# A change to a kernel

A Trainium2 kernel in Tile. Each change is traced through the code before it is run; then its result is given, and at the end why.

## The inputs

From the reference program:

~~~python
D_MODEL = 2048
BATCH = 1
SEQ = 256
DEPTH = 1
CHUNK = 64
N_MEM = 256
D_MIX = D_MODEL
DN_HEAD_DIM = 128
DN_HEADS = (D_MIX // 2) // DN_HEAD_DIM
DN_WIDTH = DN_HEADS * DN_HEAD_DIM
DN_CONV = 4
MLA_NOPE = 128
MLA_ROPE = 64
MLA_V = 128
MLA_HEADS = (D_MIX - DN_WIDTH) // MLA_V
MLA_Q_RANK = 512
MLA_KV_RANK = 256
ROPE_BASE = 10000.0
Q_BLOCK = 128
XA_HEADS = 4
XA_HEAD_DIM = D_MODEL // XA_HEADS
D_FF = ((8 * D_MODEL // 3 + 255) // 256) * 256
FFN_CONV = 3
EPS = 1e-6
kernel_name = "hybrid_deltanet_mla_memxattn_convffn"
~~~

The reference program's inputs, by name, type and shape:

~~~text
x: float32 [1, 256, 2048]
mem: float32 [1, 256, 2048]
positions: int32 [1, 256]
norm_mix: float32 [1, 2048]
w_in: float32 [1, 2048, 4944]
dn_conv: float32 [1, 4, 3072]
dn_a_log: float32 [1, 8]
dn_dt_bias: float32 [1, 8]
dn_out_norm: float32 [1, 128]
mla_q_norm: float32 [1, 512]
mla_w_qb: float32 [1, 512, 1536]
mla_kv_norm: float32 [1, 256]
mla_w_kvb: float32 [1, 256, 2048]
w_out: float32 [1, 2048, 2048]
mem_norm: float32 [2048]
norm_xattn: float32 [1, 2048]
xa_wq: float32 [1, 2048, 2048]
xa_wk: float32 [1, 2048, 2048]
xa_wv: float32 [1, 2048, 2048]
xa_wo: float32 [1, 2048, 2048]
norm_ffn: float32 [1, 2048]
ffn_w_up: float32 [1, 2048, 11264]
ffn_conv: float32 [1, 3, 11264]
ffn_conv_bias: float32 [1, 11264]
ffn_w_down: float32 [1, 5632, 2048]
norm_final: float32 [2048]
~~~

## The kernel

This version passes the check below. Parts that the changes do not touch are left out, as marked.

~~~python
import math
from contextlib import ExitStack
import numpy as np
import concourse.bass as bass
import concourse.tile as tile
from concourse import mybir
F32 = mybir.dt.float32
F32R = mybir.dt.float32r
I32 = mybir.dt.int32
AF = mybir.ActivationFunctionType
ALU = mybir.AluOpType
AX = mybir.AxisListType
PSUM = bass.MemoryType.PSUM
P = 128
T = 256
D = 2048
KC = D // P
DFF = 5632
NF = DFF // P
NH = 8
EPS = 1e-6
NEG = -1e30
LEVELS = (2, 4, 8, 16, 32, 64)
_c = 0
def _take(n):
    global _c
    r = _c
    _c += n
    return r
C_MIX, C_XA, C_FFN, C_FIN, C_MEM = (_take(KC) for _ in range(5))
C_QN, C_KVN = _take(4), _take(2)
C_DNC = _take(24 * 4)
C_FC = _take(88 * 3)
C_FB = _take(88)
C_ON = _take(1)
C_AL, C_DT = _take(1), _take(1)
NSM = _c
# ... lines 38 to 46 stand in the diff
    const = ctx.enter_context(tc.tile_pool(name="const", bufs=1))
    wpool = ctx.enter_context(tc.tile_pool(name="wpool", bufs=4))
    small = ctx.enter_context(tc.tile_pool(name="small", bufs=2))
    abpool = ctx.enter_context(tc.tile_pool(name="abpool", bufs=4))
    pg = ctx.enter_context(tc.tile_pool(name="pg", bufs=3, space=PSUM))
# ... lines 52 to 72 stand in the diff
    def gemm_block(w, nb, x):
        ps = psg()
        for hf in range(2):
            wh, wl = load_w(w[2 * nb + hf])
            for j in range(8):
                k = 8 * hf + j
                kstep(ps, wh[:, j * P:(j + 1) * P], wl[:, j * P:(j + 1) * P], x(k), k == 0, k == KC - 1)
        return ps
    def halves(ps, out):
        t = small.tile([P, T], F32, name="half", tag="half", bufs=3)
        S.copy(t, ps[:, T:2 * T])
        V.tensor_add(out, ps[:, 0:T], t)
    def split(hi, lo, src):
        S.copy(hi, src)
        V.tensor_sub(lo, src, hi.bitcast(F32))
    def split_gain(dst, src, g):
        S.activation(dst[:, 0:T], src, AF.Identity, scale=g)
        V.scalar_tensor_tensor(dst[:, T:2 * T], src, g, dst[:, 0:T].bitcast(F32), ALU.mult, ALU.subtract)
    def accum_sq(acc, src, first):
        if first:
            S.activation(acc, src, AF.Square)
# ... lines 94 to 104 stand in the diff
        ps = psa()
        PE.matmul(ps[:, :T], ones, ssq_acc, start=True, stop=True)
        r = small.tile([P, T], F32, name=nm, tag="rstd", bufs=2)
        S.activation(r, ps[:, :T], AF.Sqrt, scale=1.0 / n, bias=eps)
        V.reciprocal(r, r)
        return r
    u = hl_tile("u")
    with ExitStack() as ph:
        p1 = ph.enter_context(tc.tile_pool(name="p1", bufs=1))
        co = p1.tile([P, NCO], F32, name="co")
        tri = co[:, K_U:K_U + P]
# ... lines 116 to 181 stand in the diff
            nn = mp.tile([P, T], F32, name="nn", tag="m1k", bufs=4)
            cos = mp.tile([P, T], F32, name="cos")
            sin = mp.tile([P, T], F32, name="sin")
            V.tensor_copy(ang, posi)
            V.tensor_scalar(ang, ang, co[:, K_INV:K_INV + 1], None, ALU.mult)
            MAGIC = 1.5 * 2.0 ** 23
            V.tensor_scalar(nn, ang, 1.0 / (2 * math.pi), None, ALU.mult)
            V.tensor_scalar(nn, nn, MAGIC, None, ALU.add)
            V.tensor_scalar(nn, nn, MAGIC, None, ALU.subtract)
            c1 = 6.28125
            c2 = float(np.float32(np.round((2 * math.pi - c1) * 2 ** 20) / 2 ** 20))
            c3 = 2 * math.pi - c1 - c2
            for cc in (c1, c2, c3):
                V.scalar_tensor_tensor(ang, nn, -cc, ang, ALU.mult, ALU.add)
            V.tensor_scalar(ang, ang, 3.1415925, -3.1415925, ALU.min, ALU.max)
            S.activation(sin, ang, AF.Sin)
# ... lines 198 to 205 stand in the diff
            for i in range(4):
                in_block(i, ql[:, i])
# ... lines 208 to 217 stand in the diff
            kpe = mp.tile([P, T], F32, name="kpe")
            def rope(x1, x2, o1, o2, n):
                t = mp.tile([P, T], F32, name="rt", tag="m1k", bufs=4)
                V.tensor_mul(o1[:n], x1[:n], cos[:n])
                V.tensor_mul(t[:n], x2[:n], sin[:n])
                V.tensor_sub(o1[:n], o1[:n], t[:n])
                V.tensor_mul(o2[:n], x2[:n], cos[:n])
                V.tensor_mul(t[:n], x1[:n], sin[:n])
                V.tensor_add(o2[:n], o2[:n], t[:n])
            k1 = mp.tile([P, T], F32, name="k1", tag="ro", bufs=2)
            k2 = mp.tile([P, T], F32, name="k2", tag="ro", bufs=2)
# ... lines 229 to 232 left out
            rb, ra = slice(64, 72), slice(96, 104)
            S.activation(ex[rb], ex[rb], AF.Sigmoid)
            V.tensor_scalar(ex[ra], ex[ra], sm[ra, C_DT:C_DT + 1], None, ALU.add)
            sp = mp.tile([P, T], F32, name="sp", tag="m1k", bufs=4)
            ea = mp.tile([P, 1], F32, name="ea")
            S.activation(sp[ra], ex[ra], AF.Abs)
            S.activation(sp[ra], sp[ra], AF.Exp, scale=-1.0)
            S.activation(sp[ra], sp[ra], AF.Ln, bias=1.0)
            S.activation(ea[ra], sm[ra, C_AL:C_AL + 1], AF.Exp)
            V.scalar_tensor_tensor(ex[ra], ex[ra], 0.0, sp[ra], ALU.max, ALU.add)
            V.tensor_scalar(ex[ra], ex[ra], ea[ra], -1.0, ALU.mult, ALU.mult)
            ps = psa()
# ... lines 245 to 253 stand in the diff
                wh, wl = load_w(a["w_mla"][4 + i])
                for n in range(2):
                    ps = psg()
                    for k in range(4):
                        kstep(ps, wh[:, sl(4 * n + k)], wl[:, sl(4 * n + k)], qlh[:, k], k == 0, k == 3)
                    halves(ps, outs[n])
            for i in range(2):
                x1 = mp.tile([P, T], F32, name="qx1", tag="m1k", bufs=4)
                x2 = mp.tile([P, T], F32, name="qx2", tag="m1k", bufs=4)
                q_tile(i, (x1, x2))
                o1 = mp.tile([P, T], F32, name="o1", tag="ro", bufs=2)
                o2 = mp.tile([P, T], F32, name="o2", tag="ro", bufs=2)
                rope(x1, x2, o1, o2, P)
                for r in range(4):
                    h = 4 * i + r
                    b = 64 * (h % 2)
                    nc.gpsimd.dma_start(qpe[b:b + 32, h // 2, :], o1[32 * r:32 * r + 32])
                    nc.gpsimd.dma_start(qpe[b + 32:b + 64, h // 2, :], o2[32 * r:32 * r + 32])
            SC = float((P + 64) ** -0.5)
# ... lines 273 to 285 stand in the diff
                                 accum_out=st[:, 2 + i:3 + i])
# ... lines 287 to 304 stand in the diff
                    for k in range(2):
                        kstep(ps, wh[:, sl(2 * n + k)], wl[:, sl(2 * n + k)], clh[:, k], k == 0, k == 1)
                    halves(ps, kn[:, n])
                wh, wl = load_w(a["w_mla"][2 + i])
                for t in range(2):
                    ps = psg()
                    for k in range(2):
                        xh, xl = clh[:, k, sl(t)], clh[:, k, T + t * P:T + (t + 1) * P]
                        wk = slice(k * 512, (k + 1) * 512)
                        PE.matmul(ps, xh, wh[:, wk], start=(k == 0), stop=False)
                        PE.matmul(ps, xh, wl[:, wk], start=False, stop=False)
                        PE.matmul(ps, xl, wh[:, wk], start=False, stop=(k == 1))
                    S.copy(vm[:, t], ps)
                for j in range(2):
                    qn = mp.tile([P, 2, T], F32, name="qn", bufs=2)
# ... lines 320 to 328 stand in the diff
        def mm4(ps, lhs, rhs, start=True, stop=True, skip=False):
            for h in range(4):
# ... lines 331 to 453 stand in the diff
        for c in range(8):
            mt = mpl.tile([P, 2, T], F32, name="mt", bufs=2)
            nc.sync.dma_start(mt, a["mem"][:, 2 * c:2 * c + 2, :])
            for j in range(2):
                k = 2 * c + j
                split_gain(mh(k), mt[:, j], sm[:, C_MEM + k:C_MEM + k + 1])
                accum_sq(macc, mt[:, j], k == 0)
        rsm = rstd_row(macc, D, "rsm")
        ps = psa()
        for t in range(2):
            PE.matmul(ps[:, t:t + 1], macc[:, t * P:(t + 1) * P], ones[:, 0:1], start=True, stop=True)
        rmc = small.tile([P, 2], F32, name="rmc")
        S.activation(rmc, ps[:, 0:2], AF.Sqrt, scale=1.0 / D, bias=eps)
# ... lines 467 to 474 stand in the diff
            split_gain(xq(n), hT[:, n], sm[:, C_XA + n:C_XA + n + 1])
            accum_sq(xacc, hT[:, n], n == 0)
        kT = xp.tile([P, KC, T], F32, name="kT")
        vv = xp.tile([P, 2, D], F32, name="vv")
        def normed(ps, r, dst):
            halves(ps, dst)
            V.tensor_mul(dst, dst, r)
        for n in range(KC):
            normed(gemm_block(a["xa_wk"], n, mh), rsm, kT[:, n])
        for n in range(4):
            pss = [psg(), psg()]
            for c in range(8):
                wh, wl = load_w(a["xa_wv"][8 * n + c])
                for j in range(2):
                    k = 2 * c + j
                    wk = slice(j * 512, (j + 1) * 512)
                    for t in range(2):
                        xh, xl = mh(k)[:, t * P:(t + 1) * P], mh(k)[:, T + t * P:T + (t + 1) * P]
                        PE.matmul(pss[t], xh, wh[:, wk], start=(k == 0), stop=False)
                        PE.matmul(pss[t], xh, wl[:, wk], start=False, stop=False)
                        PE.matmul(pss[t], xl, wh[:, wk], start=False, stop=(k == KC - 1))
            for t in range(2):
# ... lines 497 to 508 stand in the diff
            split(kh[:, :, 0:T], kh[:, :, T:2 * T], kT[:, 4 * h:4 * h + 4])
            vh = xp.tile([P, 2, 2, 512], F32R, name="vh", bufs=1)
            split(vh[:, :, 0], vh[:, :, 1], vv[:, :, h * 512:(h + 1) * 512])
            pT = xp.tile([P, 2, 512], F32R, name="pTx", bufs=1)
            tp = [psa(), psa()]
            for t in range(2):
                ps = psa()
# ... lines 516 to 522 stand in the diff
                V.tensor_scalar(st[:, 0:1], st[:, 0:1], XS, None, ALU.mult)
                S.activation(s, s, AF.Exp, bias=st[:, 0:1], scale=XS, accum_out=st[:, 1:2])
                V.reciprocal(st[:, 1:2], st[:, 1:2])
                V.tensor_scalar(s, s, st[:, 1:2], None, ALU.mult)
                for m in range(2):
                    PE.transpose(tp[m][:, t * P:(t + 1) * P], s[:, m * P:(m + 1) * P], idn)
            for m in range(2):
                split(pT[:, m, 0:T], pT[:, m, T:2 * T], tp[m][:, 0:T])
            for i in range(4):
                ps = psa()
# ... lines 533 to 539 stand in the diff
            add_res(gemm_block(a["xa_wo"], n, xo), n)
        fx = hl_tile("fx")
        facc = small.tile([P, T], F32, name="facc", tag="acc", bufs=2)
        for n in range(KC):
            split_gain(fx(n), hT[:, n], sm[:, C_FFN + n:C_FFN + n + 1])
            accum_sq(facc, hT[:, n], n == 0)
# ... lines 546 to 552 stand in the diff
        for b in ub:
            V.memset(b[:, 0:2], 0.0)
        for f in range(NF):
            ys = []
            for w in range(2):
                ps = gemm_block(a["w_up"], 2 * f + w, fx)
# ... lines 559 to 565 stand in the diff
                for j in (1, 2):
                    V.scalar_tensor_tensor(y, b[:, j:j + T], sm[:, cw + j:cw + j + 1], y, ALU.mult, ALU.add)
                if w == 0:
                    S.activation(y, y, AF.Silu)
                ys.append(y)
            V.tensor_mul(ys[0], ys[0], ys[1])
            split(gk(f)[:, 0:T], gk(f)[:, T:2 * T], ys[0])
        oacc = small.tile([P, T], F32, name="oacc", tag="acc", bufs=2)
        for n in range(KC):
            ps = psg()
            for c in range(6):
                nk = 8 if c < 5 else 4
                o = n * NF * P + c * 1024
                wh, wl = load_w(a["w_down"][n, :, c * 1024:c * 1024 + nk * P], nk * P)
                for j in range(nk):
                    k = 8 * c + j
                    kstep(ps, wh[:, j * P:(j + 1) * P], wl[:, j * P:(j + 1) * P], gk(k), k == 0, k == NF - 1)
            add_res(ps, n)
            accum_sq(oacc, hT[:, n], n == 0)
        rso = rstd_row(oacc, D, "rso")
        for n in range(KC):
            V.scalar_tensor_tensor(hT[:, n], hT[:, n], sm[:, C_FIN + n:C_FIN + n + 1], rso, ALU.mult, ALU.mult)
            if n % 4 == 3:
                nc.sync.dma_start(a["out"][:, n - 3:n + 1, :], hT[:, n - 3:n + 1])
def _feat(v):
    return v.reshape(-1, P).T
def _blocks(w):
    k, n = w.shape
    return np.ascontiguousarray(w.reshape(k // P, P, n // P, P).transpose(2, 1, 0, 3)).reshape(n // P, P, k)
def _halves(w):
# ... lines 596 to 602 stand in the diff
    c[:, K_ID:K_ID + P] = np.eye(P)
    c[:, K_ONE:K_ONE + P] = 1.0
    c[:, K_ET:K_ET + P] = np.where(up, 0.0, NEG)
    def lv(s):
        r, q = i[:, None], i[None, :]
        return (r // (2 * s) == q // (2 * s)) & (r % (2 * s) >= s) & (q % (2 * s) < s)
    c[:, K_M1:K_M1 + P] = -lv(1).T.astype(np.float32)
    for n, s in enumerate(LEVELS):
        c[:, K_LV + n * P:K_LV + (n + 1) * P] = lv(s)
    m = np.zeros((P, 3 * P), np.float32)
    q, k = i[:, None] // 64, np.arange(T)[None, :] // 64
    m[:, 0:P] = np.where(k[:, :P] <= q, 0.0, NEG)
    m[:, P:] = np.where(k <= q + 2, 0.0, NEG)
    c[:, K_MLA:K_MLA + 3 * P] = m
    inv = np.float32(10000.0) ** (-np.arange(0, 64, 2, dtype=np.float32) / np.float32(64))
    c[:, K_INV] = np.tile(inv.astype(np.float32), 4)
    return c
def _layout(i):
    f = {k: np.asarray(v) for k, v in i.items()}
    r = {}
    for n in ("x", "mem"):
        r[n] = np.ascontiguousarray(f[n][0].T.reshape(KC, P, T).transpose(1, 0, 2))
    r["pos"] = np.ascontiguousarray(f["positions"].reshape(T))
    r["co"] = _consts()
    sm = np.zeros((P, NSM), np.float32)
    for c, n in ((C_MIX, "norm_mix"), (C_XA, "norm_xattn"), (C_FFN, "norm_ffn"), (C_FIN, "norm_final"),
                 (C_MEM, "mem_norm"), (C_QN, "mla_q_norm"), (C_KVN, "mla_kv_norm"), (C_FB, "ffn_conv_bias"),
                 (C_ON, "dn_out_norm")):
        v = _feat(f[n].reshape(-1))
        sm[:, c:c + v.shape[1]] = v
    sm[:, C_DNC:C_DNC + 96] = f["dn_conv"][0].T.reshape(24, P, 4).transpose(1, 0, 2).reshape(P, 96)
    sm[:, C_FC:C_FC + 264] = f["ffn_conv"][0].T.reshape(88, P, 3).transpose(1, 0, 2).reshape(P, 264)
    sm[96:104, C_AL] = f["dn_a_log"][0]
    sm[96:104, C_DT] = f["dn_dt_bias"][0]
    r["sm"] = sm
    w = f["w_in"][0]
    z = np.zeros((D, 24), np.float32)
    q, k, v, zz = (w[:, j * 1024:(j + 1) * 1024] for j in range(4))
    cols = [w[:, 4112:4624], w[:, 4624:4880], w[:, 4880:4944], w[:, 4096:4104], z, w[:, 4104:4112], z]
    for h in range(NH):
# ... lines 643 to 647 left out
    kb = _blocks(np.ascontiguousarray(kvb[:, :, 0]).reshape(256, 1024))
    tiles = [kb[4 * j:4 * j + 4].transpose(1, 0, 2).reshape(P, 1024) for j in range(2)]
# ... lines 650 to 682 left out
~~~

## The check

Each version is built for the chip and then run in the instruction-level simulator with its race detector on. The run must end, and the outputs must be finite and agree with the reference within bounds. A version can fail by a data race, a semaphore race, a deadlock, NaN or inf, wrong values, a read of memory that it has not written, or a refusal by the build. The simulator fills memory that was never written with NaN and refuses most reads of bytes that still belong to an earlier tile. Tile gives a tile its slot at its first write; tiles of one tag take their slots in the order in which the code first writes them, while other ready work may be reordered; a deadlock over slots is found when the kernel is built.

## Change 1, to the kernel above

~~~diff
--- before.py
+++ after.py
@@ -38,9 +38,10 @@
 _c = 0
 K_ID, K_ONE, K_U, K_ET, K_M1 = (_take(P) for _ in range(5))
 K_LV = _take(P * len(LEVELS))
-K_MLA = _take(3 * P)
 K_INV = _take(1)
 NCO = _c
+K_MLA = _take(3 * P)
+NCA = _c
 def trunk(ctx, tc, a):
     nc = tc.nc
     V, S, PE = nc.vector, nc.scalar, nc.tensor
@@ -52,21 +53,29 @@
     pa = ctx.enter_context(tc.tile_pool(name="pa", bufs=5, space=PSUM))
     def psg():
         return pg.tile([P, 512], F32, name="psg", tag="psg")
-    def psa():
-        return pa.tile([P, 512], F32, name="psa", tag="psa")
-    def hl_half(nm):
-        return abpool.tile([P, 8, 512], F32R, name=nm, tag="hl")
-    def hl_tile(nm):
-        ts = [hl_half(nm + "0"), hl_half(nm + "1")]
+    def psa(tag="a"):
+        return pa.tile([P, 512], F32, name="ps" + tag, tag=tag, bufs=1 if tag == "c" else 2)
+    def hl_half(nm, pool=abpool):
+        return pool.tile([P, 8, 512], F32R, name=nm, tag="hl")
+    def hl_tile(nm, pool=abpool):
+        ts = [hl_half(nm + "0"), hl_half(nm + "1", pool)]
         return lambda k: ts[k // 8][:, k % 8]
-    def load_w(src, n=1024):
-        raw = wpool.tile([P, 1024], F32, name="raw", tag="raw")
-        nc.sync.dma_start(raw[:, :n], src)
+    def split_w(raw, n, pieces=1):
         wh = wpool.tile([P, 1024], F32R, name="wh", tag="wh")
         wl = wpool.tile([P, 1024], F32R, name="wl", tag="wl")
-        S.copy(wh[:, :n], raw[:, :n])
-        V.tensor_sub(wl[:, :n], raw[:, :n], wh[:, :n].bitcast(F32))
+        m = n // pieces
+        for i in range(pieces):
+            c = slice(i * m, (i + 1) * m)
+            S.copy(wh[:, c], raw[:, c])
+            V.tensor_sub(wl[:, c], raw[:, c], wh[:, c].bitcast(F32))
         return wh, wl
+    def load_w(src, n=1024, pieces=1):
+        raw = wpool.tile([P, 1024], F32, name="raw", tag="raw")
+        m = n // pieces
+        for i in range(pieces):
+            c = slice(i * m, (i + 1) * m)
+            nc.sync.dma_start(raw[:, c], src[:, c])
+        return split_w(raw, n, pieces)
     def kstep(ps, wh, wl, xh2, first, last):
         PE.matmul(ps[:, 0:512], wh, xh2, start=first, stop=last, skip_group_check=True)
         PE.matmul(ps[:, 0:256], wl, xh2[:, 0:256], start=False, stop=last, skip_group_check=True)
@@ -94,11 +103,11 @@
         else:
             sq = small.tile([P, T], F32, name="sq", tag="sq")
             S.activation(sq, src, AF.Square)
-            V.tensor_add(acc, acc, sq)
+            nc.gpsimd.tensor_add(acc, acc, sq)
     cg = const.tile([P, 2 * P], F32, name="cg")
     sm = const.tile([P, NSM], F32, name="sm")
     eps = const.tile([P, 1], F32, name="eps")
-    lnq = const.tile([P, 1], F32, name="lnq")
+    epq = const.tile([P, 1], F32, name="epq")
     ones = cg[:, K_ONE:K_ONE + P]
     idn = cg[:, K_ID:K_ID + P]
     def rstd_row(ssq_acc, n, nm):
@@ -116,66 +125,75 @@
         def bc(c0, n):
             return co[:, c0:c0 + P].unsqueeze(1).to_broadcast([P, n, P])
         acc = small.tile([P, T], F32, name="acc", tag="acc", bufs=2)
-        xpool = tc.tile_pool(name="xpool", bufs=2)
-        xpl = xpool.__enter__()
-        for c in range(4):
-            xt = xpl.tile([P, 4, T], F32, name="xt", tag="xt", bufs=2)
-            nc.sync.dma_start(xt, a["x"][:, 4 * c:4 * c + 4, :])
-            if c == 0:
-                nc.sync.dma_start(sm, a["sm"])
-                V.memset(eps, EPS)
-                V.memset(lnq, math.log(P ** -0.5))
-            for j in range(4):
-                k = 4 * c + j
-                split_gain(u(k), xt[:, j], sm[:, C_MIX + k:C_MIX + k + 1])
-            for j in range(4):
-                accum_sq(acc, xt[:, j], c == 0 and j == 0)
-        nc.sync.dma_start(cg, a["co"][:, 0:2 * P])
-        nc.sync.dma_start(co, a["co"])
-        rs0 = rstd_row(acc, D, "rs0")
-        xpool.__exit__(None, None, None)
+        V.memset(eps, EPS)
+        V.memset(epq, P * EPS * EPS)
+        with tc.tile_pool(name="xpool", bufs=1) as xpl:
+            xt = xpl.tile([P, KC, T], F32, name="xt")
+            nc.sync.dma_start(sm[:, 0:KC], a["sm"][:, 0:KC])
+            raw0 = wpool.tile([P, 1024], F32, name="raw", tag="raw")
+            for c in range(4):
+                nc.sync.dma_start(raw0[:, c * 256:(c + 1) * 256], a["w_in"][0][:, c * 256:(c + 1) * 256])
+                nc.sync.dma_start(xt[:, 2 * c:2 * c + 2], a["x"][:, 2 * c:2 * c + 2, :])
+            w0 = [split_w(raw0, 1024, 4)]
+            nc.sync.dma_start(xt[:, 8:12], a["x"][:, 8:12, :])
+            w0.append(load_w(a["w_in"][1], pieces=2))
+            nc.sync.dma_start(xt[:, 12:16], a["x"][:, 12:16, :])
+            for k in range(KC):
+                split_gain(u(k), xt[:, k], sm[:, C_MIX + k:C_MIX + k + 1])
+            ps0 = psg()
+            for k in range(KC):
+                wh, wl = w0[k // 8]
+                j = k % 8
+                kstep(ps0, wh[:, j * P:(j + 1) * P], wl[:, j * P:(j + 1) * P], u(k), k == 0, k == KC - 1)
+            ps1 = gemm_block(a["w_in"], 1, u)
+            nc.sync.dma_start(cg, a["co"][:, 0:2 * P])
+            nc.sync.dma_start(sm[:, KC:NSM], a["sm"][:, KC:NSM])
+            nc.sync.dma_start(co, a["co"][:, 0:NCO])
+            for k in range(KC):
+                accum_sq(acc, xt[:, k], k == 0)
+            rs0 = rstd_row(acc, D, "rs0")
         def in_block(nb, out):
-            ps = gemm_block(a["w_in"], nb, u)
-            halves(ps, out)
+            halves((ps0, ps1)[nb] if nb < 2 else gemm_block(a["w_in"], nb, u), out)
             V.tensor_mul(out, out, rs0)
-        def rsq_row(src_chunks, n, nm, bias=None):
-            ps = psa()
-            m = len(src_chunks)
-            for i, s in enumerate(src_chunks):
-                sq = small.tile([P, T], F32, name="sq", tag="sq")
-                S.activation(sq, s, AF.Square)
-                PE.matmul(ps[:, :T], ones, sq, start=(i == 0), stop=(i == m - 1))
-            r = p1.tile([P, T], F32, name=nm, tag="rsq", bufs=2)
-            S.activation(r, ps[:, :T], AF.Ln, scale=1.0 / n, bias=eps)
-            if bias is None:
-                S.activation(r, r, AF.Exp, scale=-0.5)
-            else:
-                S.activation(r, r, AF.Exp, scale=-0.5, bias=bias)
-            return r
         ex = p1.tile([P, T], F32, name="ex")
         gbT = p1.tile([P, 2, P], F32, name="gbT")
         cbuf = [p1.tile([P, T + 3], F32, name=f"cbuf{i}") for i in range(2)]
         for b in cbuf:
             V.memset(b[:, 0:3], 0.0)
-        qkvT = {}
+        qkv, lkn = {}, {}
         cnt = [0]
-        def dn_qkv(hd, w):
-            nb = 7 + hd * 3 + w
-            cb = cbuf[cnt[0] % 2]
-            cnt[0] += 1
-            in_block(nb, cb[:, 3:3 + T])
-            t = p1.tile([P, T], F32, name=f"qkv{w}", tag=f"qkv{w}", bufs=NH)
-            ch = C_DNC + (w * NH + hd) * 4
-            S.activation(t, cb[:, 0:T], AF.Copy, scale=sm[:, ch:ch + 1])
-            for j in range(1, 4):
-                V.scalar_tensor_tensor(t, cb[:, j:j + T], sm[:, ch + j:ch + j + 1], t, ALU.mult, ALU.add)
-            S.activation(t, t, AF.Silu)
-            if w < 2:
-                r = rsq_row([t], 1.0, "rqk", bias=lnq if w == 0 else None)
-                V.tensor_mul(t, t, r)
-            qkvT[hd, w] = t
+        def dn_qkv(g):
+            for w in range(3):
+                t = p1.tile([P, 4, T], F32, name=f"qkv{w}", bufs=2)
+                qkv[g, w] = t
+                for i in range(4):
+                    hd = 4 * g + i
+                    cb = cbuf[cnt[0] % 2]
+                    cnt[0] += 1
+                    in_block(7 + hd * 3 + w, cb[:, 3:3 + T])
+                    ch = C_DNC + (w * NH + hd) * 4
+                    S.activation(t[:, i], cb[:, 0:T], AF.Copy, scale=sm[:, ch:ch + 1])
+                    for j in range(1, 4):
+                        V.scalar_tensor_tensor(t[:, i], cb[:, j:j + T], sm[:, ch + j:ch + j + 1], t[:, i],
+                                               ALU.mult, ALU.add)
+                    if (w, i) != (2, 3):
+                        yield
+                S.activation(t, t, AF.Silu)
+            sq = p1.tile([P, 4, T], F32, name="ksq", tag="sq4")
+            S.activation(sq, qkv[g, 1], AF.Square)
+            ps = psg()
+            for t in range(2):
+                for h in range(4):
+                    c = 4 * t + h
+                    PE.matmul(ps[:, c:c + 1], sq[:, h, t * P:(t + 1) * P], ones[:, 0:1], start=True, stop=True)
+            lk = p1.tile([P, 2, 4], F32, name="lk", bufs=2)
+            S.activation(lk, ps[:, 0:8].rearrange("p (t h) -> p t h", t=2), AF.Ln, bias=eps)
+            lkn[g] = lk
+            yield
         with ExitStack() as ms:
             mp = ms.enter_context(tc.tile_pool(name="mla", bufs=1))
+            cm = mp.tile([P, 3 * P], F32, name="cm")
+            nc.sync.dma_start(cm, a["co"][:, K_MLA:K_MLA + 384])
             posi = mp.tile([P, T], I32, name="posi", tag="m1k", bufs=4)
             nc.gpsimd.dma_start(posi, a["pos"].partition_broadcast(P))
             ang = mp.tile([P, T], F32, name="ang", tag="m1k", bufs=4)
@@ -198,8 +216,8 @@
             S.activation(cos, ang, AF.Sin, scale=0.5)
             S.activation(cos, cos, AF.Square)
             V.tensor_scalar(cos, cos, -2.0, 1.0, ALU.mult, ALU.add)
-            ql = mp.tile([P, 4, T], F32, name="ql")
-            cl = mp.tile([P, 2, T], F32, name="cl")
+            ql = mp.tile([P, 4, T], F32, name="ql", tag="kn")
+            cl = mp.tile([P, 2, T], F32, name="cl", tag="vm")
             lath = hl_half("lath")
             qlh, clh = lath[:, 0:4], lath[:, 4:6]
             om = hl_half("om")
@@ -208,10 +226,19 @@
             for i in range(2):
                 in_block(4 + i, cl[:, i])
             in_block(6, ex)
-            for lat, dst, n, cg in ((ql, qlh, 4, C_QN), (cl, clh, 2, C_KVN)):
-                r = rsq_row([lat[:, i] for i in range(n)], n * P, "rlat")
+            ps = psa()
+            for c, lat, n in ((0, ql, 4), (T, cl, 2)):
                 for i in range(n):
-                    V.scalar_tensor_tensor(lat[:, i], lat[:, i], sm[:, cg + i:cg + i + 1], r, ALU.mult, ALU.mult)
+                    sq = small.tile([P, T], F32, name="sq", tag="sq")
+                    S.activation(sq, lat[:, i], AF.Square, scale=(n * P) ** -0.5)
+                    PE.matmul(ps[:, c:c + T], ones, sq, start=(i == 0), stop=(i == n - 1))
+            rl = mp.tile([P, 512], F32, name="rl")
+            S.activation(rl, ps, AF.Ln, bias=eps)
+            S.activation(rl, rl, AF.Exp, scale=-0.5)
+            for c, lat, n, dst, cg in ((0, ql, 4, qlh, C_QN), (T, cl, 2, clh, C_KVN)):
+                for i in range(n):
+                    V.scalar_tensor_tensor(lat[:, i], lat[:, i], sm[:, cg + i:cg + i + 1], rl[:, c:c + T],
+                                           ALU.mult, ALU.mult)
                     split(dst[:, i, 0:T], dst[:, i, T:2 * T], lat[:, i])
             kx2 = mp.tile([P, T], F32, name="kx2", tag="m1k", bufs=4)
             nc.gpsimd.dma_start(kx2[0:32], ex[32:64])
@@ -245,9 +272,9 @@
             for t in range(2):
                 PE.transpose(ps[:, t * P:(t + 1) * P], ex[:, t * P:(t + 1) * P], idn)
             S.copy(gbT, ps[:, 0:2 * P].rearrange("p (t c) -> p t c", t=2))
-            for hd in range(4):
-                for w in range(3):
-                    dn_qkv(hd, w)
+            for _ in dn_qkv(0):
+                pass
+            g1 = dn_qkv(1)
             qpe = mp.tile([P, 4, T], F32, name="qpe")
             sl = lambda j: slice(j * P, (j + 1) * P)
             def q_tile(i, outs):
@@ -273,13 +300,13 @@
             def attend(h, qn, kn, vm):
                 b = 64 * (h % 2)
                 pr = slice(b, b + 64)
-                ps = psa()
+                ps = psa("a")
                 for c0, q0, nk in ((0, 0, P), (P, P, T)):
                     PE.matmul(ps[:, c0:c0 + nk], qn[:, q0:q0 + P], kn[:, 0:nk], start=True, stop=False)
                     PE.matmul(ps[:, c0:c0 + nk], qpe[pr, h // 2, q0:q0 + P], kpe[pr, 0:nk], start=False, stop=True)
-                s = mp.tile([P, 3 * P], F32, name="s", tag="s", bufs=3)
+                s = mp.tile([P, 3 * P], F32, name="s", tag="s", bufs=2)
                 st = mp.tile([P, 4], F32, name="st", tag="st", bufs=3)
-                V.scalar_tensor_tensor(s, ps[:, 0:384], SC, co[:, K_MLA:K_MLA + 384], ALU.mult, ALU.add)
+                V.scalar_tensor_tensor(s, ps[:, 0:384], SC, cm, ALU.mult, ALU.add)
                 for i, (c0, nk) in enumerate(((0, P), (P, T))):
                     V.tensor_reduce(st[:, i:i + 1], s[:, c0:c0 + nk], AX.X, ALU.max, negate=True)
                     S.activation(s[:, c0:c0 + nk], s[:, c0:c0 + nk], AF.Exp, bias=st[:, i:i + 1],
@@ -287,18 +314,18 @@
                 V.reciprocal(st[:, 2:4], st[:, 2:4])
                 for i, (c0, nk) in enumerate(((0, P), (P, T))):
                     V.tensor_scalar(s[:, c0:c0 + nk], s[:, c0:c0 + nk], st[:, 2 + i:3 + i], None, ALU.mult)
-                pt = psa()
+                pt = psa("c")
                 for j in range(3):
                     PE.transpose(pt[:, sl(j)], s[:, sl(j)], idn)
                 pT = mp.tile([P, 3 * P], F32, name="pT", tag="pT", bufs=2)
                 S.copy(pT, pt[:, 0:384])
-                po = psa()
+                po = psa("b")
                 PE.matmul(po[:, 0:T], vm[:, 0], pT[:, 0:T], start=True, stop=False, skip_group_check=True)
                 PE.matmul(po[:, P:T], vm[:, 1], pT[:, T:3 * P], start=False, stop=True, skip_group_check=True)
                 split(om[:, h, 0:T], om[:, h, T:2 * T], po[:, 0:T])
             for i in range(2):
-                kn = mp.tile([P, 4, T], F32, name="kn")
-                vm = mp.tile([P, 2, 512], F32, name="vm")
+                kn = mp.tile([P, 4, T], F32, name="kn", tag="kn")
+                vm = mp.tile([P, 2, 512], F32, name="vm", tag="vm")
                 wh, wl = load_w(a["w_mla"][i])
                 for n in range(4):
                     ps = psg()
@@ -320,9 +347,7 @@
                     q_tile(2 + 2 * i + j, (qn[:, 0], qn[:, 1]))
                     for n in range(2):
                         attend(4 * i + 2 * j + n, qn[:, n], kn[:, 2 * j + n], vm[:, :, sl(2 * j + n)])
-            for hd in range(4, NH):
-                for w in range(3):
-                    dn_qkv(hd, w)
+                        next(g1, None)
         dp = ph.enter_context(tc.tile_pool(name="dn", bufs=1))
         def per4(ps):
             return ps.rearrange("p (h c) -> p h c", h=4)
@@ -331,123 +356,173 @@
                 PE.matmul(ps[:, h * P:(h + 1) * P], lhs(h), rhs(h), start=start, stop=stop, skip_group_check=skip)
         gc = dp.tile([P, 2, NH], F32, name="gc")
         ngc = dp.tile([P, 2, NH], F32, name="ngc")
-        nbe = dp.tile([P, NH], F32, name="nbe")
         ps = psa()
         for t in range(2):
             PE.matmul(ps[:, t * NH:(t + 1) * NH], tri, gbT[:, t, 96:104], start=True, stop=True)
         S.copy(gc, ps[:, 0:2 * NH].rearrange("p (t h) -> p t h", t=2))
         S.mul(ngc, gc, -1.0)
-        S.activation(nbe, gc[:, 1], AF.Exp)
-        V.scalar_tensor_tensor(nbe, nbe, -1.0, gbT[:, 1, 64:72], ALU.mult, ALU.mult)
-        for g in range(2):
+        ofs = {}
+        def delta(g):
             hs = [4 * g + i for i in range(4)]
-            Tt, At, bv = {}, {}, {}
-            kdc = qd = None
+            qT, kT, vT = (qkv[g, w] for w in range(3))
+            g4 = slice(4 * g, 4 * g + 4)
+            nb = dp.tile([P, 2, 4], F32, name="nb", bufs=2)
+            bk = dp.tile([P, 2, 4], F32, name="bk", bufs=2)
+            nbe = dp.tile([P, 4], F32, name="nbe", bufs=2)
+            V.scalar_tensor_tensor(nb, lkn[g], -0.5, ngc[:, :, g4], ALU.mult, ALU.add)
+            S.activation(bk, lkn[g], AF.Exp, scale=-0.5)
+            V.tensor_mul(bk, bk, gbT[:, :, 64 + 4 * g:68 + 4 * g])
+            S.activation(nbe, gc[:, 1, g4], AF.Exp)
+            V.scalar_tensor_tensor(nbe, nbe, -1.0, bk[:, 1], ALU.mult, ALU.mult)
+            tks = [slice(0, P), slice(P, T)]
+            ch = "ab"
+            et, kb, dd, at, tt, bv = ([None, None] for _ in range(6))
             for t in range(2):
-                tk = slice(t * P, (t + 1) * P)
-                gr = psa()
+                gr = psa(ch[t])
                 mm4(gr, lambda h: gbT[:, t, 96 + hs[h]:97 + hs[h]].to_broadcast([P, P]), lambda h: tri)
-                et = dp.tile([P, 4, P], F32, name="et", tag="et", bufs=2)
-                V.tensor_add(et, per4(gr), bc(K_ET, 4))
-                for h in range(4):
-                    S.activation(et[:, h], et[:, h], AF.Exp, bias=ngc[:, t, hs[h]:hs[h] + 1])
+                et[t] = dp.tile([P, 4, P], F32, name="et", tag="et", bufs=2)
+                V.tensor_add(et[t], per4(gr), bc(K_ET, 4))
                 if t == 0:
                     kdc = dp.tile([P, 4], F32, name="kdc", tag="kdc", bufs=2)
-                    V.tensor_add(kdc, per4(gr)[:, :, P - 1], ngc[:, 0, 4 * g:4 * g + 4])
+                    V.tensor_add(kdc, per4(gr)[:, :, P - 1], nb[:, 0])
                     S.activation(kdc, kdc, AF.Exp)
-                    s1d = dp.tile([P, 4], F32, name="s1d", tag="s1d", bufs=2)
                 else:
                     qd = dp.tile([P, 4, P], F32, name="qd", tag="qd", bufs=1)
                     S.activation(qd, per4(gr), AF.Exp)
+                    V.tensor_mul(qd, qd, qT[:, :, P:T])
+                for h in range(4):
+                    S.activation(et[t][:, h], et[t][:, h], AF.Exp, bias=nb[:, t, h:h + 1])
+                br = psa(ch[t])
+                mm4(br, lambda h: bk[:, t, h:h + 1].to_broadcast([P, P]), lambda h: idn)
+                kb[t] = dp.tile([P, 4, P], F32, name="kb", tag="bv", bufs=2)
+                V.tensor_mul(kb[t], per4(br), kT[:, :, tks[t]])
+            for t in range(2):
+                pm = psa(ch[t])
+                mm4(pm, lambda h: kT[:, h, tks[t]], lambda h: kb[t][:, h])
+                pq = psa(ch[t])
+                mm4(pq, lambda h: kT[:, h, tks[t]], lambda h: qT[:, h, tks[t]])
+                dd[t] = dp.tile([P, 4, P], F32, name="dd", tag="dd", bufs=2)
+                V.tensor_mul(dd[t], per4(pm), et[t])
+                at[t] = dp.tile([P, 4, P], F32, name="at", tag="at", bufs=2)
+                V.tensor_mul(at[t], per4(pq), et[t])
+                tt[t] = dp.tile([P, 4, P], F32, name="tt", tag="tt", bufs=2)
+                V.tensor_mul(tt[t], dd[t], bc(K_M1, 4))
+                V.tensor_add(tt[t], tt[t], bc(K_ID, 4))
+            for li in range(len(LEVELS)):
+                xx, yy = [None, None], [None, None]
+                for t in range(2):
+                    px = psa(ch[t])
                     for h in range(4):
-                        V.tensor_mul(qd[:, h], qd[:, h], qkvT[hs[h], 0][:, tk])
-                br = psa()
-                mm4(br, lambda h: gbT[:, t, 64 + hs[h]:65 + hs[h]].to_broadcast([P, P]), lambda h: idn)
-                kb = dp.tile([P, 4, P], F32, name="kb", tag="kb", bufs=1)
-                for h in range(4):
-                    V.tensor_mul(kb[:, h], br[:, h * P:(h + 1) * P], qkvT[hs[h], 1][:, tk])
-                pm = psa()
-                mm4(pm, lambda h: qkvT[hs[h], 1][:, tk], lambda h: kb[:, h])
-                pq = psa()
-                mm4(pq, lambda h: qkvT[hs[h], 1][:, tk], lambda h: qkvT[hs[h], 0][:, tk])
-                dd = dp.tile([P, 4, P], F32, name="dd", tag="dd", bufs=2)
-                V.tensor_mul(dd, per4(pm), et)
-                at = dp.tile([P, 4, P], F32, name="at", tag="at", bufs=2)
-                V.tensor_mul(at, per4(pq), et)
-                At[t] = at
-                tt = dp.tile([P, 4, P], F32, name="tt", tag="tt", bufs=2)
-                V.tensor_mul(tt, dd, bc(K_M1, 4))
-                V.tensor_add(tt, tt, bc(K_ID, 4))
-                for li in range(len(LEVELS)):
-                    px = psa()
+                        PE.transpose(px[:, h * P:(h + 1) * P], tt[t][:, h], idn)
+                    xx[t] = dp.tile([P, 4, P], F32, name="xx", tag="xx", bufs=2)
+                    S.copy(xx[t], per4(px))
+                for t in range(2):
+                    py = psa(ch[t])
+                    mm4(py, lambda h: dd[t][:, h], lambda h: xx[t][:, h])
+                    yy[t] = dp.tile([P, 4, P], F32, name="yy", tag="yy", bufs=2)
+                    V.tensor_mul(yy[t], per4(py), bc(K_LV + li * P, 4))
+                for t in range(2):
+                    pz = psa(ch[t])
+                    mm4(pz, lambda h: yy[t][:, h], lambda h: tt[t][:, h])
+                    V.tensor_sub(tt[t], tt[t], per4(pz))
+                if li == 1:
+                    for t in range(2):
+                        pv = psa("c")
+                        for h in range(4):
+                            PE.transpose(pv[:, h * P:(h + 1) * P], vT[:, h, tks[t]], idn)
+                        bv[t] = dp.tile([P, 4, P], F32, name="bv", tag="bv", bufs=2)
+                        for h in range(4):
+                            S.activation(bv[t][:, h], pv[:, h * P:(h + 1) * P], AF.Copy,
+                                         scale=gbT[:, t, 64 + hs[h]:65 + hs[h]])
+                    pk = psa("c")
                     for h in range(4):
-                        PE.transpose(px[:, h * P:(h + 1) * P], tt[:, h], idn)
-                    xx = dp.tile([P, 4, P], F32, name="xx", tag="xx", bufs=2)
-                    S.copy(xx, per4(px))
-                    py = psa()
-                    mm4(py, lambda h: dd[:, h], lambda h: xx[:, h])
-                    yy = dp.tile([P, 4, P], F32, name="yy", tag="yy", bufs=2)
-                    V.tensor_mul(yy, per4(py), bc(K_LV + li * P, 4))
-                    pz = psa()
-                    mm4(pz, lambda h: yy[:, h], lambda h: tt[:, h])
-                    V.tensor_sub(tt, tt, per4(pz))
-                Tt[t] = tt
-                pv = psa()
-                for h in range(4):
-                    PE.transpose(pv[:, h * P:(h + 1) * P], qkvT[hs[h], 2][:, tk], idn)
-                b_ = dp.tile([P, 4, P], F32, name="bv", tag="bv", bufs=2)
-                for h in range(4):
-                    S.activation(b_[:, h], pv[:, h * P:(h + 1) * P], AF.Copy, scale=gbT[:, t, 64 + hs[h]:65 + hs[h]])
-                bv[t] = b_
-            pk = psa()
-            for h in range(4):
-                PE.transpose(pk[:, h * P:(h + 1) * P], qkvT[hs[h], 1][:, 0:P], idn)
-            kd = dp.tile([P, 4, P], F32, name="kd", tag="kb", bufs=1)
-            for h in range(4):
-                S.activation(kd[:, h], pk[:, h * P:(h + 1) * P], AF.Copy, scale=kdc[:, h:h + 1])
-            vn = {}
-            pv = psa()
-            mm4(pv, lambda h: Tt[0][:, h], lambda h: bv[0][:, h])
+                        PE.transpose(pk[:, h * P:(h + 1) * P], kT[:, h, 0:P], idn)
+                    kd = dp.tile([P, 4, P], F32, name="kd", tag="et", bufs=2)
+                    for h in range(4):
+                        S.activation(kd[:, h], pk[:, h * P:(h + 1) * P], AF.Copy, scale=kdc[:, h:h + 1])
+            vn = [None, None]
+            pv = psa("a")
+            mm4(pv, lambda h: tt[0][:, h], lambda h: bv[0][:, h])
             vn[0] = dp.tile([P, 4, P], F32, name="vn", tag="xx", bufs=2)
             S.copy(vn[0], per4(pv))
-            s1p = psa()
+            s1p = psa("b")
             mm4(s1p, lambda h: kd[:, h], lambda h: vn[0][:, h])
             s1 = dp.tile([P, 4, P], F32, name="s1", tag="yy", bufs=2)
             S.copy(s1, per4(s1p))
-            pk = psa()
-            mm4(pk, lambda h: qkvT[hs[h], 1][:, P:T], lambda h: s1[:, h])
+            pk = psa("c")
+            mm4(pk, lambda h: kT[:, h, P:T], lambda h: s1[:, h])
             for h in range(4):
-                V.scalar_tensor_tensor(bv[1][:, h], pk[:, h * P:(h + 1) * P], nbe[:, hs[h]:hs[h] + 1], bv[1][:, h],
+                V.scalar_tensor_tensor(bv[1][:, h], pk[:, h * P:(h + 1) * P], nbe[:, h:h + 1], bv[1][:, h],
                                        ALU.mult, ALU.add)
-            pv = psa()
-            mm4(pv, lambda h: Tt[1][:, h], lambda h: bv[1][:, h])
+            pv = psa("c")
+            mm4(pv, lambda h: tt[1][:, h], lambda h: bv[1][:, h])
             vn[1] = dp.tile([P, 4, P], F32, name="vn", tag="xx", bufs=2)
             S.copy(vn[1], per4(pv))
-            for h in range(4):
-                po = psa()
-                PE.matmul(po[:, 0:P], vn[0][:, h], At[0][:, h], start=True, stop=True)
-                PE.matmul(po[:, P:T], s1[:, h], qd[:, h], start=True, stop=False)
-                PE.matmul(po[:, P:T], vn[1][:, h], At[1][:, h], start=False, stop=True)
-                hd = hs[h]
-                qkvT[hd, 3] = dp.tile([P, T], F32, name="of", tag="of", bufs=NH)
-                r = rsq_row([po[:, 0:T]], P, "ro")
-                V.tensor_mul(qkvT[hd, 3], po[:, 0:T], r)
+            qs = p1.tile([P, 4, T], F32, name="qsq", tag="sq4")
+            S.activation(qs, qT, AF.Square, scale=(P * EPS) ** 0.5)
+            pn = psa("c")
+            for t in range(2):
+                for h in range(4):
+                    PE.matmul(pn[:, 4 * t + h:4 * t + h + 1], qs[:, h, tks[t]], ones[:, 0:1], start=True, stop=True)
+            on = dp.tile([P, 2, 4], F32, name="on", bufs=2)
+            for t in range(2):
+                po = psa(ch[t])
+                if t == 0:
+                    mm4(po, lambda h: at[0][:, h], lambda h: vn[0][:, h])
+                else:
+                    for h in range(4):
+                        c = slice(h * P, (h + 1) * P)
+                        PE.matmul(po[:, c], qd[:, h], s1[:, h], start=True, stop=False)
+                        PE.matmul(po[:, c], at[1][:, h], vn[1][:, h], start=False, stop=True)
+                sq = dp.tile([P, 4, P], F32, name="osq", tag="yy", bufs=2)
+                for h in range(4):
+                    S.activation(sq[:, h], po[:, h * P:(h + 1) * P], AF.Square, scale=P ** -0.5,
+                                 accum_out=on[:, t, h:h + 1])
+                V.tensor_add(on[:, t], on[:, t], pn[:, 4 * t:4 * t + 4])
+                S.activation(on[:, t], on[:, t], AF.Ln, bias=epq)
+                S.activation(on[:, t], on[:, t], AF.Exp, scale=-0.5)
+                ot = dp.tile([P, 4, P], F32, name="ot", tag="dd", bufs=2)
+                for h in range(4):
+                    V.tensor_scalar(ot[:, h], po[:, h * P:(h + 1) * P], on[:, t, h:h + 1], None, ALU.mult)
+                pf = psa(ch[t])
+                for h in range(4):
+                    PE.transpose(pf[:, h * P:(h + 1) * P], ot[:, h], idn)
+                if t == 0:
+                    of = dp.tile([P, 4, T], F32, name="of", bufs=2)
+                    ofs[g] = of
+                S.copy(of[:, :, tks[t]], per4(pf))
+        delta(0)
+        for _ in g1:
+            pass
         od = hl_half("od")
-        for hd in range(NH):
-            z = p1.tile([P, T], F32, name="z", tag="z", bufs=2)
-            in_block(31 + hd, z)
+        def gate(g):
+            z = p1.tile([P, 4, T], F32, name="z", bufs=1)
+            for i in range(4):
+                in_block(31 + 4 * g + i, z[:, i])
             S.activation(z, z, AF.Silu)
-            V.scalar_tensor_tensor(z, qkvT[hd, 3], sm[:, C_ON:C_ON + 1], z, ALU.mult, ALU.mult)
-            split(od[:, hd, 0:T], od[:, hd, T:2 * T], z)
-    hpool = ctx.enter_context(tc.tile_pool(name="hpool", bufs=1))
-    hT = hpool.tile([P, KC, T], F32, name="hT")
-    def add_res(ps, n):
-        V.tensor_add(hT[:, n], hT[:, n], ps[:, T:2 * T])
-        V.tensor_add(hT[:, n], hT[:, n], ps[:, 0:T])
-    for c in range(4):
-        nc.sync.dma_start(hT[:, 4 * c:4 * c + 4, :], a["x"][:, 4 * c:4 * c + 4, :])
+            for i in range(4):
+                V.scalar_tensor_tensor(z[:, i], ofs[g][:, i], sm[:, C_ON:C_ON + 1], z[:, i], ALU.mult, ALU.mult)
+            split(od[:, 4 * g:4 * g + 4, 0:T], od[:, 4 * g:4 * g + 4, T:2 * T], z)
+        gate(0)
+        delta(1)
+        gate(1)
+        hT = abpool.tile([P, KC, T], F32, name="hT", tag="hl")
+        for c in range(4):
+            nc.sync.dma_start(hT[:, 4 * c:4 * c + 4, :], a["x"][:, 4 * c:4 * c + 4, :])
+        def add_res(ps, n):
+            V.tensor_add(hT[:, n], hT[:, n], ps[:, T:2 * T])
+            V.tensor_add(hT[:, n], hT[:, n], ps[:, 0:T])
+        def out_half(hf, src):
+            for n in range(KC):
+                wh, wl = load_w(a["w_out"][2 * n + hf])
+                ps = psg()
+                for j in range(8):
+                    kstep(ps, wh[:, j * P:(j + 1) * P], wl[:, j * P:(j + 1) * P], src[:, j], j == 0, j == 7)
+                add_res(ps, n)
+        out_half(0, om)
+    x2pool = ctx.enter_context(tc.tile_pool(name="x2pool", bufs=1))
     with ExitStack() as ph:
-        mh = hl_tile("mh")
+        mh = hl_tile("mh", x2pool)
         mpool = tc.tile_pool(name="mpool", bufs=2)
         mpl = mpool.__enter__()
         macc = small.tile([P, T], F32, name="macc", tag="acc", bufs=2)
@@ -467,8 +542,7 @@
         V.reciprocal(rmc, rmc)
         mpool.__exit__(None, None, None)
         xp = ph.enter_context(tc.tile_pool(name="xp", bufs=1))
-        for n in range(KC):
-            add_res(gemm_block(a["w_out"], n, lambda k: om[:, k] if k < 8 else od[:, k - 8]), n)
+        out_half(1, od)
         xq = hl_tile("xq")
         xacc = small.tile([P, T], F32, name="xacc", tag="acc", bufs=2)
         for n in range(KC):
@@ -497,12 +571,12 @@
                 cs = slice(n * 512, (n + 1) * 512)
                 V.tensor_scalar(vv[:, t, cs], pss[t], rmc[:, t:t + 1], None, ALU.mult)
         rsx = rstd_row(xacc, D, "rsx")
-        xo = hl_tile("xo")
+        xo = hl_tile("xo", x2pool)
         XS = float(512 ** -0.5)
         for h in range(4):
             qh = xp.tile([P, 4, 512], F32R, name="qh", bufs=1)
             for i in range(4):
-                q = small.tile([P, T], F32, name="q", tag="tf", bufs=2)
+                q = xp.tile([P, T], F32, name="q", tag="tf", bufs=2)
                 normed(gemm_block(a["xa_wq"], 4 * h + i, xq), rsx, q)
                 split(qh[:, i, 0:T], qh[:, i, T:2 * T], q)
             kh = xp.tile([P, 4, 512], F32R, name="kh", bufs=1)
@@ -516,7 +590,7 @@
                 for i in range(4):
                     kstep(ps, qh[:, i, t * P:(t + 1) * P], qh[:, i, T + t * P:T + (t + 1) * P], kh[:, i],
                           i == 0, i == 3)
-                s = small.tile([P, T], F32, name="sx", tag="tf", bufs=2)
+                s = xp.tile([P, T], F32, name="sx", bufs=2)
                 st = small.tile([P, 2], F32, name="stx", tag="stx", bufs=2)
                 halves(ps, s)
                 V.tensor_reduce(st[:, 0:1], s, AX.X, ALU.max, negate=True)
@@ -533,7 +607,7 @@
                 cs = slice(i * P, (i + 1) * P)
                 for m in range(2):
                     kstep(ps, vh[:, m, 0, cs], vh[:, m, 1, cs], pT[:, m], m == 0, m == 1)
-                t_ = small.tile([P, T], F32, name="xt_", tag="tf", bufs=2)
+                t_ = xp.tile([P, T], F32, name="xt_", bufs=2)
                 halves(ps, t_)
                 split(xo(4 * h + i)[:, 0:T], xo(4 * h + i)[:, T:2 * T], t_)
         for n in range(KC):
@@ -546,7 +620,7 @@
     with ExitStack() as ph:
         fp = ph.enter_context(tc.tile_pool(name="fp", bufs=1))
         rsf = rstd_row(facc, D, "rsf")
-        ga = hl_tile("ga")
+        ga = hl_tile("ga", x2pool)
         gb = fp.tile([P, NF - KC, 512], F32R, name="gb")
         gk = lambda k: ga(k) if k < KC else gb[:, k - KC]
         ub = [fp.tile([P, T + 2], F32, name=f"ub{i}") for i in range(2)]
@@ -559,7 +633,7 @@
                 b = ub[w]
                 halves(ps, b[:, 2:2 + T])
                 V.tensor_mul(b[:, 2:2 + T], b[:, 2:2 + T], rsf)
-                y = small.tile([P, T], F32, name=f"y{w}", tag=("half" if w else "tf"), bufs=3 if w else 2)
+                y = fp.tile([P, T], F32, name=f"y{w}", bufs=1)
                 cw = C_FC + (w * NF + f) * 3
                 cb = C_FB + w * NF + f
                 S.activation(y, b[:, 0:T], AF.Identity, scale=sm[:, cw:cw + 1], bias=sm[:, cb:cb + 1])
@@ -596,7 +670,7 @@
     n, p, k = w.shape
     return np.ascontiguousarray(w.reshape(n, p, k // 1024, 1024).transpose(0, 2, 1, 3)).reshape(-1, p, 1024)
 def _consts():
-    c = np.zeros((P, NCO), np.float32)
+    c = np.zeros((P, NCA), np.float32)
     i = np.arange(P)
     up = (i[:, None] <= i[None, :])
     c[:, K_U:K_U + P] = up
~~~

### Trace

1. Hunks in order.
- Constants: `K_MLA` moves behind `NCO`; `NCA` is new.
- PSUM: `psa(tag)` has tags a, b (2 buffers each) and c (1).
- `hl_tile(nm, pool)` draws only its second half from `pool`; `split_w` and `load_w` gain pieces.
- `accum_sq` adds on gpsimd; `epq` replaces `lnq`.
- Start: one `xt`, `raw0`, early `ps0`/`ps1`, and `sm` and `cg` loaded in parts.
- `dn_qkv` becomes a generator with tiles of four heads and `lk`.
- MLA: `cm`, `ql`/`cl` on tags kn/vm, `rl`, and `next(g1, None)`.
- Delta: both chunks interleaved, q and k norms folded, output norm by token.
- `gate`, `hT` in `abpool`, `out_half`, `x2pool`, and tiles moved to `xp` and `fp`.

2. Constants. `co` has 5·128 + 6·128 + 1 = 1409 columns and is filled from `a["co"][:, 0:NCO]`. The mask sits at 1409..1792, `_consts` allocates `NCA`, and `cm` loads `K_MLA:K_MLA + 384`. No remaining printed read takes the mask from `co`. The DRAM declaration is left out.

3. PSUM space: pg 3 + a 2 + b 2 + c 1 = 8 banks, exactly the eight in the Trainium skill's PSUM page. Can `ps0` and `ps1` starve pg? They hold two of three slots until `in_block(0)` and `in_block(1)`. Between them `rstd_row` uses tag a, and the next psg is block 2, traced after both reads. Closed.

4. Start-up reads. `split_gain` needs `sm` columns 0..15, loaded by `sm[:, 0:KC]` with `C_MIX` = 0. `ones` is read in `rstd_row` after the `cg` DMA; `eps` is memset earlier. `raw0` is written in four 256-column pieces, and `split_w(raw0, 1024, 4)` reads the same pieces. `xt` chunks: c=0..3 give 0..7, then 8:12 and 12:16, so all 16 are written. The gpsimd add has SBUF operands only. The loop variable `cg` later shadows the tile, but `ones` and `idn` are already views and the DMA is past.

5. Latent norms share one bank: q in 0:256, kv in 256:512. Does the second start damage the first? The start clears bits over the bank, not data, and the q group's four matmuls have ended. Scales 512^-0.5 and 256^-0.5 give means, then Ln and Exp(-0.5) give rsqrt. `ql` and `cl` are last read by the splits, before `kn` and `vm` are first written.

6. Generator count. Yields: 4 + 4 + 3 + 1 = 12. `dn_qkv(0)` is exhausted. `g1` advances 8 times through eight `attend` calls and the rest follows `delta(0)`. `delta(0)` reads only `qkv[0, w]` and `lkn[0]`; `delta(1)` comes after `for _ in g1`. Tag sq4 order is ksq0, qsq0, ksq1, qsq1, each finished before the next.

7. Key norm. `lk` column 4t+h is ln(Σk²+eps) per token. `nb` = -0.5·lk - gc puts rk on the key's partition in `et` and `kdc`. `bk` = rk·beta goes through `br` onto `kb`'s columns. `pm` thus carries rk on both sides, `pq` on the key only. `nbe` = -exp(gc)·bk carries rk for `pk` against `s1`. Every former normalised k is accounted for.

8. Query norm. With raw o' = o·√P·N and N² = Σq²+eps, o·rsqrt(mean o²+eps) equals o'·rsqrt(mean o'² + P·eps·N²). The code adds accum(o'²/P), `pn` = P·EPS·Σq² and bias P·EPS²: equal. `accum_out` writes all four `on` columns before the add. Orientation: lhsT `at` [key, query] and rhs `vn` [key, dv] give [query, dv], matching `on` per partition; the transpose into `pf` restores [dv, query] for `of`. For t=1 each head's start and accumulate pair ends before the next head's start.

9. Slots in `delta`. Tag bv: `kb[0]`, `kb[1]` end at `pm`, then `bv[0]`, `bv[1]`. Tag et: both end at `at`, then `kd`. Tag xx: last-level `xx` ends at `py`, then `vn`. Tag yy: `s1`, osq0, then osq1; osq1 follows the matmuls reading `s1`, and osq0 is free after its own writes. Tag dd: last read is the last `py`, then `ot`. Tag c: each `pv`, `pk` is consumed before the next; `pn` lives to the last `on` add with no other c tile between. Tag a at the end: `po` and `pf` take two. Does any write need a slot freed only by a later instruction? None found.

10. `abpool`, 4 slots: u0, u1, lath, om; od takes lath. `hT` is 16·256·4 = 16384 bytes, the same as a half, and its DMA follows the last use of `u` in `gate(1)`, so it takes one u slot; mh0 takes the other, mh1 `x2pool`. `out_half(0, om)` and `out_half(1, od)` free two for xq0 and xq1. xo0 follows mh0, xo1 follows mh1, both after the V loop. fx takes the xq slots, ga0 follows xo0, ga1 follows xo1. Live at the end: hT, fx0, fx1, ga0, which is four. `out_half` loads `2n + hf`, matching `gemm_block`'s halves.

11. SBUF, each tile rounded to 32 bytes, against about 208 KiB. Common: const 3264, wpool 49152, abpool 65536, small 9312; sum 127264. p1: 5664 + 1024 + 1024 + 2112 + 24576 + 4096 + 64 + 4096 = 42656. dn: seven tags of 4096 = 28672, qd 2048, of 8192, small ones 448; 39360. Total 209280, fits by about 3,500.

12. Attention phase: 127264 + x2pool 16384 + xp (kT 16384, vv 16384, qh, kh, vh 8192 each, pTx 4096, q, sx, xt_ 2048 each = 67584) = 211232, fits by about 1,600. FFN: 143648 + 57344 + 2112 + 2048 = 205152. MLA: 169920 plus about 35 KiB, about 205.8 thousand bytes. The usable size is approximate in the SBUF page, so this margin is the residual risk.

13. Moved temporaries: `y0`, `y1` with one buffer each are read by the multiply and split before the next f rewrites them. Names differ, so they do not share a tag. `ub` pads are still memset. `z` with one buffer is read by the split before `gate(1)`.

14. Weighing: no fault was met. The riskiest new access is the `hT` DMA into a slot that `u` held; it closes because the last `in_block` of `gate(1)` precedes it and Tile orders the release. The tight space in step 12 and the left-out DRAM declaration keep some doubt. The forecast is a pass.

Verdict before the run: it passes the check (chance of passing: 80 in 100).

### Result

The version deadlocked.

~~~text
DeadlockException: Deadlock detected!
Tile kh_6734 (needed by I-6735, InstTensorCopy from kernel.py::95) is waiting for a slot of tag 'kh' (without tag= or offset=, a tile's tag is its name) of pool 'xp' (bufs=1); all of that tag's slots are held by kh_6426.
Tile vh_6737 (needed by I-6738, InstTensorCopy from kernel.py::95) is waiting for a slot of tag 'vh' (without tag= or offset=, a tile's tag is its name) of pool 'xp' (bufs=1); all of that tag's slots are held by vh_6429.
Tile psa_6456 (needed by I-6457, InstMatmult from kernel.py::80) is waiting for a slot of tag 'a' of pool 'pa' (bufs=2); all of that tag's slots are held by psa_6433, psa_6434.
Tile psg_6683 (needed by I-6690, InstMatmult from kernel.py::80) is waiting for a slot of tag 'psg' (without tag= or offset=, a tile's tag is its name) of pool 'pg' (bufs=3); all of that tag's slots are held by psg_6527, psg_6579, psg_6631.
Tile wh_6890 (needed by I-6892, InstTensorCopy from kernel.py::69) is waiting for a slot of tag 'wh' (without tag= or offset=, a tile's tag is its name) of pool 'wpool' (bufs=4); all of that tag's slots are held by wh_6686, wh_6708, wh_6838, wh_6860.
Tile raw_6992 (needed by I-6993, InstDMACopy from kernel.py::77) is waiting for a slot of tag 'raw' (without tag= or offset=, a tile's tag is its name) of pool 'wpool' (bufs=4); all of that tag's slots are held by raw_6888, raw_6910, raw_6940, raw_6962.
If the tiles on a line above must be live at the same time, raise bufs= for their tag or give some of them another tag.
  line 752, in kernel: with tile.TileContext(nc) as tc, ExitStack() as ctx:
~~~

## Trying a fix

The message's root line is `psa_6456`: it waits for tag `a` (bufs=2), held by `psa_6433` and `psa_6434`. In the cross-attention head loop, `tp = [psa(), psa()]` and `ps = psa()` all take the new default tag `a`. At t=0 `ps` is written first and freed by `halves`; the t=0 transposes then give both slots to `tp`. They are freed only by the splits after the t loop, which need t=1's transposes, and those need t=1's `ps`. Three banks are needed where two exist; before, five were shared. The change in `psa` from one tag to three set it off. The `kh`, `vh`, psg, `wh` and `raw` lines follow. A repair must put `tp` on another tag with two slots. Tag `b` has them and is idle here; `c` has one, and the eight banks are full. No other printed place holds three.

~~~diff
--- before.py
+++ after.py
@@ -585,5 +585,5 @@
             split(vh[:, :, 0], vh[:, :, 1], vv[:, :, h * 512:(h + 1) * 512])
             pT = xp.tile([P, 2, 512], F32R, name="pTx", bufs=1)
-            tp = [psa(), psa()]
+            tp = [psa("b"), psa("b")]
             for t in range(2):
                 ps = psa()
~~~

`tp` now holds both `b` slots across the t loop while each `ps` takes an `a` slot, freed by `halves`. The delta phase has finished with `b`, and the next head's `tp` waits only for this head's splits. The bank count stays at eight. What remains is a fault hidden behind the deadlock: the `abpool` rotation into the FFN, or values in the folded norms. Recounting both shows nothing, so a pass is likely. Chance of passing: 88 in 100.

The patched version passed the check.

The run confirms that moving `tp` to tag `b` ends the deadlock and that nothing hidden behind it fails the check; the patched version was not run on a chip. The patch cures the fault for the check. It gives up no part of the change: `ps` keeps both `a` slots, and the t=0 and t=1 score tiles can still overlap. No other printed place needs mending. The try's sentence that a repair "must put `tp` on another tag" is too strict: with `tp` left on `a`, giving the score tile `ps` of the t loop tag `b` or `c` would break the same cycle, because `halves` frees that tile before the next one is written. That variant was not run.

## Why change 1 failed

The deciding rule is Tile's stated one: a tile takes its slot at its first write, and tiles of one tag share only that tag's buffers, so a free bank under tag `b` or `c` does not help a tile of tag `a`. Before the change these lines were protected by the single tag with five buffers, which held both `tp` tiles and a `ps` at once.

On a chip. The build stops while the instructions are being ordered, so no program exists and nothing reaches a chip.

The trace in hindsight. The place no step visited is the memory-attention loop, whose `tp = [psa(), psa()]` and `ps = psa()` the diff leaves unedited while changing what `psa()` means. Step 3 counted 3 + 2 + 2 + 1 = 8 banks and asked only whether pg could starve. Step 9 asked "Does any write need a slot freed only by a later instruction? None found", but walked only the tiles of `delta`. Step 12 added SBUF bytes for the attention phase and did not look at its PSUM tiles. Step 14 then said "no fault was met" and named the `hT` DMA as the riskiest access.

It was assumed that callers outside the edited parts still had enough slots.

Step 1 says that `sm` and `cg` are loaded in parts; only `sm` is, and `cg` is still filled by one DMA. The byte sums of steps 11 and 12 are 32 too low: `rmc` has no `bufs=` in the pool `small`, whose default is two, so small is 9344 and not 9312. Common is then 127296, and the printed totals still fit, by about 3,500 in step 11 and by about 1,500 in the attention phase.

To carry over. When a change splits one pool tag into several smaller ones behind a helper with a default, count the simultaneously live tiles at every call that still takes the default, the unedited ones included. A total of banks that fits says nothing about the slots of one tag.
